# A change to a kernel

A Trainium2 kernel in raw Bass. Each change is traced through the code before it is run; then its result is given, and at the end why.

## The inputs

From the reference program:

~~~python
D_MODEL = 1024
BATCH = 1
SEQ = 512
DEPTH = 2
GRID_W = 64
CTX_LEN = 256
D_MIX = D_MODEL
GROUP_W = D_MIX // 4
HEAD_DIM = 64
NA_HEADS = GROUP_W // HEAD_DIM
NA_WIN_ROWS = 8
NA_WIN_COLS = 16
CONV_CH = GROUP_W
CONV_K = 31
GQA_Q_HEADS = GROUP_W // HEAD_DIM
GQA_KV_HEADS = GQA_Q_HEADS // 2
DIFF_HEADS = 4
DIFF_QK_DIM = GROUP_W // (2 * DIFF_HEADS)
DIFF_V_DIM = 2 * DIFF_QK_DIM
N_EXPERTS = 16
D_EXPERT = D_MODEL
EC_CAPACITY_FACTOR = 2
Q_BLOCK = 128
ROPE_BASE = 10000.0
EPS = 1e-6
IN_SPLITS = (
    NA_HEADS * HEAD_DIM, NA_HEADS * HEAD_DIM, NA_HEADS * HEAD_DIM,
    2 * CONV_CH,
    GQA_Q_HEADS * HEAD_DIM, GQA_KV_HEADS * HEAD_DIM, GQA_KV_HEADS * HEAD_DIM,
    2 * DIFF_HEADS * DIFF_QK_DIM, 2 * DIFF_HEADS * DIFF_QK_DIM, DIFF_HEADS * DIFF_V_DIM,
)
D_IN = sum(IN_SPLITS)
IN_OFFSETS = tuple(int(v) for v in np.cumsum(IN_SPLITS)[:-1])
kernel_name = "hybrid_parallel_group_diffusion_block"
~~~

The reference program's inputs, by name, type and shape:

~~~text
x: float32 [1, 512, 1024]
c: float32 [1, 1024]
ctx: float32 [1, 256, 1024]
c_ctx: float32 [1024]
norm1_g: float32 [2, 1024]
w_mod: float32 [2, 1024, 6144]
b_mod: float32 [2, 6144]
w_in: float32 [2, 1024, 2560]
na_rpb: float32 [2, 4, 15, 31]
conv_dw_w: float32 [2, 31, 256]
conv_dw_b: float32 [2, 256]
conv_ln_g: float32 [2, 256]
conv_ln_b: float32 [2, 256]
conv_pw_w: float32 [2, 256, 256]
conv_pw_b: float32 [2, 256]
gqa_qn_g: float32 [2, 64]
gqa_kn_g: float32 [2, 64]
diff_lq1: float32 [2, 32]
diff_lk1: float32 [2, 32]
diff_lq2: float32 [2, 32]
diff_lk2: float32 [2, 32]
diff_norm_g: float32 [2, 64]
w_out: float32 [2, 1024, 1024]
norm2_g: float32 [2, 1024]
w_router: float32 [2, 1024, 16]
w_gate: float32 [2, 16, 1024, 1024]
w_up: float32 [2, 16, 1024, 1024]
w_down: float32 [2, 16, 1024, 1024]
final_g: float32 [1024]
~~~

## The kernel

This version passes the check below. Parts that the changes do not touch are left out, as marked.

~~~python
from contextlib import ExitStack
import math
import numpy as np
import concourse.bass as bass
from concourse import mybir
F32 = mybir.dt.float32
I32 = mybir.dt.int32
U32 = mybir.dt.uint32
ALU = mybir.AluOpType
ACT = mybir.ActivationFunctionType
AX = mybir.AxisListType
P = 128
D = 1024
KD = D // P
LAT, CTX = 512, 256
TOK = LAT + CTX
TL, TC = LAT // P, CTX // P
LAYERS = 2
# ... lines 19 to 24 left out
E = 16
# ... lines 26 to 28 left out
BLK = 512
MOD_BLOCKS = 6 * D // BLK
IN_BLOCKS = 5
OUT_BLOCKS = D // BLK
PAIRS = E // 2
# ... lines 34 to 37 left out
for _name, _n in (("router", KD * E), ("b_mod", 96), ("norm1", 16), ("norm2", 16), ("taps", 2 * TAPS), ("dw_b", 2), ("ln_g", 2),
                  ("ln_b", 2), ("pw_b", 2), ("qn", 1), ("kn", 1), ("dn", 1), ("lam", 4 * DQ),
# ... lines 40 to 45 left out
for _name, _n in (("ident", P), ("ones_d", P), ("ones_c", P), ("ones_h", P), ("swap32", P), ("swap16", P),
                  ("mask", GRID_W), ("eps", 1), ("pick", 4)):
# ... lines 48 to 60 left out
TA_AT = TAB_AT + 4 * LAT
TB_AT = TA_AT + TOK
# ... lines 63 to 65 left out
EX_AT = PT_AT + N_PT * 2 * TOK
# ... lines 67 to 88 left out
def program(nc, a, out):
    ctx = ExitStack()
    with ctx:
# ... lines 92 to 102 left out
        mod = sb("mod", [P, LAYERS, 48, 2])
# ... lines 104 to 109 left out
        rows_l = ctx.enter_context(nc.sbuf_tensor("rows_l", [P, PAIRS], I32))
        rows_c = ctx.enter_context(nc.sbuf_tensor("rows_c", [64, PAIRS], I32))
# ... lines 112 to 115 left out
        ps = ctx.enter_context(nc.psum_tensor("ps", [P, 8, 512], F32))
# ... lines 117 to 154 left out
        slot_l, gate_l, gate_c = view(SLOT_AT, PAIRS), view(SLOT_AT + 8, E), view(SLOT_AT + 24, PAIRS)
        slot_c = view(SLOT_AT + 32, PAIRS)
# ... lines 157 to 163 left out
        MOD_TOK = {"start": [view(EX_AT + 3 * TOK + i * 256, 256) for i in range(4)], "in": [view(TA_AT, 256), view(TB_AT, 256)],
                   "context": [view(MODC_AT + i * 256, 256) for i in range(2)],
# ... lines 166 to 174 left out
        names = ("loaded x_loaded stored cond_tanh cond_done mod_mm mod_cp mod_pk mod_ev self0 gain_done lam_dot lam_exp fin_mm fin_sq "
                 "fin_root fin_rinv fin_out y_zero iota_ld y_back e_addl e_addc").split()
        sig = {n: ctx.enter_context(nc.semaphore(n)) for n in names}
# ... lines 178 to 188 left out
        per_layer = "tap e_clear u_st e_s e_g e_xmm e_xev e_gu e_tanh e_h e_dn e_y e_sc e_acc self".split()
# ... lines 190 to 194 left out
            for n in per_layer:
                sig[n, l] = ctx.enter_context(nc.semaphore(f"{n}_{l}"))
        def parts_of(l, second=False):
            both = [(0, LAT, 0), (LAT, CTX, 1)]
            return both[:1] if (l and second) else both
        IN_ORDER = (1, 2, 0, 3, 4)
# ... lines 201 to 212 stand in the diff
                at[key] = n_at
                n_at += 1
            at["exp", l] = n_at
            n_at += 12 * PAIRS
        LAST_7 = at["exp", 0] + max(j for j, s in enumerate(EXP_SLOTS[0]) if s == 7)
        FILLS = KD + KD // 2
# ... lines 219 to 223 left out
        for l in range(LAYERS):
            assert len(STREAMS[l]) == len(SLOTS[l])
            for s in [*SLOTS[l], *(EXP_SLOTS[l] * (12 * PAIRS))[:12 * PAIRS]]:
# ... lines 227 to 237 left out
        P_STEPS = [("blk", 0), v[0], v[1], ("mod", 4), v[2], ("pick", 4), v[3], ("mod", 5), v[4], ("pick", 5), v[5],
                   ("t", 4), ("t", 5)]
        P_STEPS += [("blk", 1), ("t", 6), ("mod", 6), ("t", 7), ("pick", 6), ("mod", 7), ("pick", 7), ("t", 8), ("t", 9)]
        P_STEPS += [("blk", 2)] + [("t", i) for i in (0, 1, 2, 3)]
        P_STEPS += [("blk", 3), ("t", 10), ("c_mean",)] + values(1)[:3] + [("c_sq",)] + values(1)[3:5] + [("c_var",)]
        P_STEPS += values(1)[5:] + [("t", 11), ("c_tanh",), ("t", 12), ("c_pw", 0), ("hn_sq", 0), ("hn_sq", 1)]
        P_STEPS += [("blk", 4), ("t", 13), ("hn", 0), ("c_pw", 1), ("t", 14), ("hn", 1), ("hn_sq", 2)]
# ... lines 245 to 251 stand in the diff
        def t_width(l, kind):
            return TOK if (l == 0 or kind == "k") else LAT
        HN_BANK = (4, 4, 6)
        HN = [(4, "q"), (5, "q"), (6, "k")]
        ROPE = [(7, "swap16", 2), (8, "swap16", 2), (9, "swap16", 2), (10, "swap16", 2),
                (4, "swap32", 0), (5, "swap32", 0), (6, "swap32", 0)]
# ... lines 258 to 306 left out
        def bias_table(l):
            return slots[slot_of[at["bias", l]]].rearrange("p k n -> p (k n)")[:, 0:4 * BIAS_DR * GRID_W]
        def pair_at(x):
            return 4.0 / 3.0 * x
        def fill_at(f):
            q, j, _ = f
# ... lines 313 to 319 stand in the diff
            sp.dma_start(cond[:], a["cond"]).then_inc(sig["loaded"], 16)
            sp.dma_start(const[:], a["const"]).then_inc(sig["loaded"], 16)
            sp.dma_start(small[:], a["small"]).then_inc(sig["loaded"], 16)
            def fill(n, src):
                s = slot_of[n]
                if turn_of[n]:
                    sp.wait_ge(used[s], turn_of[n])
                dst = slots[s]
                if n == at["bias", 0] or n == at["bias", 1]:
                    dst = dst.rearrange("p k n -> p (k n)")[:, 0:4 * BIAS_DR * GRID_W]
                sp.dma_start(dst, src).then_inc(filled[s], 16)
            sp.dma_start(h[:], a["x"]).then_inc(sig["x_loaded"], 16)
            for l in range(LAYERS):
                for key in STREAMS[l]:
                    if key == ("mod", MOD_R[0]):
                        sp.wait_ge(sig["dn_sq", 0], 1)
                    if key[0] == "mod":
                        fill(at[key], a["w_mod"][key[1] // MOD_BLOCKS, key[1] % MOD_BLOCKS])
                    elif key[0] == "bias":
                        fill(at[key], a["rpb"][l])
                    elif key[0] == "in":
                        fill(at[key], a["w_in"][l, IN_ORDER[key[2]]])
                    else:
# ... lines 343 to 348 stand in the diff
                        sp.wait_ge(sig["dn_sq", l], since("dn_sq", l) + 1)
                    elif j < 9 and s == 6:
                        sp.wait_ge(sig["u_st", l], 16 * (TL + (TC if l == 0 else 0)))
                    elif j < 9 and s == 7:
                        sp.wait_ge(sig["ut_ev", l], since("ut_ev", l) + 2 * (TL + (TC if l == 0 else 0)))
                    fill(at["exp", l] + j, a["w_exp"][l, j // 12, j % 12])
            for k in range(KD):
                sp.wait_ge(sig["fin_out"], k + 1)
                sp.dma_start(out[:, k, :], u[:, k, 0:LAT]).then_inc(sig["stored"], 16)
            sp.wait_ge(sig["stored"], 16 * KD)
        @block.tensor
        def _(pe):
# ... lines 361 to 369 left out
            def pay():
                while owed:
                    release(owed.pop(0))
            def mod_products(m, bank):
                w = ready(at["mod", m])
                if m in MOD_LATE:
                    pe.wait_ge(sig["mod_ev"], m)
                elif m >= MOD_R[2]:
                    pe.wait_ge(sig["mod_cp"], m - 1)
                elif m >= 4:
                    pe.wait_ge(sig["mod_ev"], m - 1)
                for k in range(KD):
                    for c in range(2):
                        g = 2 * c + k % 2
                        mm = pe.matmul(ps[32 * g:32 * g + 32, bank, 0:256], cond_w[:, k, :],
                                       w[:, k, 256 * c:256 * c + 256], start=k < 2, stop=k >= KD - 2,
                                       tile_position=(0, 32 * g))
                mm.then_inc(sig["mod_mm"], 1)
                pay()
                owed.append((at["mod", m], sig["mod_mm"], m + 1))
            def mod_pick(m, bank, tok, c0=256):
                pe.wait_ge(sig["mod_cp"], m + 1)
                for x in range(2):
                    mm = pe.matmul(ps[:, bank, c0 + 4 * x:c0 + 4 + 4 * x], tok[:, P * x:P * x + P], cst("pick"),
                                   start=True, stop=True)
                mm.then_inc(sig["mod_pk"], 1)
            def modulation(ms):
                for m in ms:
                    mod_products(m, mod_bank(m))
                    if m > ms[0]:
                        mod_pick(m - 1, mod_bank(m - 1), MOD_TOK["start"][(m - 1) % 4])
                pay()
                mod_pick(ms[-1], mod_bank(ms[-1]), MOD_TOK["start"][ms[-1] % 4])
# ... lines 403 to 410 left out
            for l in range(LAYERS):
                if l == 0:
                    norm_sum("n1", l, parts_of(l))
                    pe.wait_ge(sig["cond_done"], 1)
                    modulation(range(4))
# ... lines 416 to 420 left out
                for step in P_STEPS:
# ... lines 422 to 429 left out
                    elif what == "t":
# ... lines 431 to 441 left out
                        pay()
                        now = (at["in", l, blk], sig["t_mm", l], since("t_mm", l) + nt)
                    elif what == "v":
# ... lines 445 to 459 left out
                        pay()
                        now = (at["in", l, blk], sig["v_mm", l], since("v_mm", l) + nv)
                    elif what == "mod" and l == 0:
                        mod_products(step[1], 6 + step[1] % 2)
                    elif what == "pick" and l == 0:
                        mod_pick(step[1], 6 + step[1] % 2, MOD_TOK["in"][step[1] % 2])
# ... lines 466 to 514 left out
                            pe.wait_ge(sig["rp_done", l], since("rp_done", l) + i - 1)
                        if i >= 4:
                            pe.wait_ge(sig["hn_done", l], since("hn_done", l) + i - 3)
                        pe.matmul(ps[:, 2 * (i % 2), :], cst(perm), qk[:, tile, 0:LAT], start=True,
                                  stop=True).then_inc(sig["rp_mm", l], 1)
                pay()
# ... lines 521 to 537 stand in the diff
                        qt, kt, rows, _ = sources(kind, g)
                        if i:
                            pe.wait_ge(s["s_max"], s0["units"] + 2 * i)
                        q0 = P * t if where == "lat" else LAT + P * t
                        if where == "lat":
                            cuts = [(0, LAT, TOK, LAT), (1, CTX, TOK, 2 * LAT), (0, 0, LAT, 0), (1, 0, CTX, TOK)]
# ... lines 544 to 569 left out
                    elif what == "values":
# ... lines 571 to 577 left out
                        for x, kt in enumerate(ktiles):
                            for e in range(2):
                                p, y = at_l.heads[h0 + e]
                                v0 = sources(*at_l.pairs[p][:2])[3][y]
                                c0 = P * (len(ktiles) * e + x)
                                mm = pe.matmul(ps[64 * e:64 * e + 64, 7, 0:P], val[:, kt, v0:v0 + HD], pt[:, i % N_PT, c0:c0 + P],
# ... lines 584 to 597 stand in the diff
                        mm = pe.matmul(ps[:, 2 * i + c, 0:n], cst("ones_h"), ex[:, i, t0:t0 + n], start=True, stop=True)
                    mm.then_inc(sig["dn_mm", l], 1)
                pe.wait_ge(sig["c_y", l], since("c_y", l) + 1)
                for i in range(KD):
                    blk, ct = i // 4, i % 4
                    if ct == 0:
# ... lines 604 to 613 left out
                    pay()
                    if ct == 3:
                        owed.append((at["out", l, blk], sig["o_mm", l], since("o_mm", l) + i + 1))
                pay()
# ... lines 618 to 624 left out
                pay()
                if l == 0:
                    pe.wait_ge(sig["o_ev", l], KD)
                    for m in MOD_N:
                        mod_products(m, 4 + m % 2)
                    pay()
                    for m in MOD_N:
                        mod_pick(m, 4 + m % 2, MOD_TOK["out"][m % 2])
# ... lines 633 to 648 left out
                if l == 0:
                    pe.wait_ge(sig["mod_ev"], MOD_R[0])
# ... lines 651 to 665 left out
                if both:
                    for m in MOD_R:
                        mod_products(m, 6 + m % 2)
                        if m > MOD_R[0]:
                            mod_pick(m - 1, 2, MOD_TOK["out"][(m - 1) % 2], 8 * (m - 1 - MOD_R[0]))
                    pay()
                    mod_pick(MOD_R[-1], 2, MOD_TOK["out"][MOD_R[-1] % 2], 8 * (MOD_R[-1] - MOD_R[0]))
                pe.wait_ge(sig["r_rank", l], since("r_rank", l) + 1)
                for x in range(4 if both else 2):
# ... lines 675 to 681 stand in the diff
                    for g in groups:
                        pe.wait_ge(sig["e_xev", l], cnt * 4 + max(g - 1, 0))
                        for y in range(2):
                            d0 = P * (2 * g + y)
                            mm = pe.transpose(ps[:, 6 + g % 2, XW * y:XW * y + P], xt[:, d0:d0 + P], cst("ident"))
                            if both:
                                mm = pe.transpose(ps[:, 6 + g % 2, XW * y + P:XW * y + 192], xc[0:64, d0:d0 + P],
                                                  cst("ident", 64)[:, 0:64])
                        mm.then_inc(sig["e_xmm", l], 1)
                NI = 3 if both else 2
                DN = 3 * 2 if both else 2 * 2
# ... lines 693 to 715 left out
                def y_fill(n):
                    if n == 0:
                        pe.wait_ge(sig["y_back"], 16 * (TL + TC))
                        pe.wait_ge(sig["e_xev", l], 4 * PAIRS)
                    if n >= 2:
                        pe.wait_ge(sig["e_acc", l], n - 1)
                    for x in range(4):
                        dt, t = (n, x) if n < KD else (2 * (n - KD) + x // 2, TL + x % 2)
                        mm = pe.transpose(ps[:, 6 + n % 2, P * x:P * x + P], y_back[:, t, P * dt:P * dt + P], cst("ident"))
# ... lines 725 to 730 stand in the diff
                        pe.wait_ge(sig["e_xev", l], pp * 8 + (half_p + 1) * 4)
                        n0 = at["exp", l] + 12 * (2 * pp + half_p)
                        held = []
                        ht0 = pp * (2 * NI) + (l * 3 * PAIRS + NI * half_p)
                        def tokens(k, i):
                            x0 = (0, 64, 128, 160)[i]
                            return xe[buf][:, k, x0:x0 + (64 if i < 2 else 32)]
                        def hidden(k, i):
                            return he[i][:, k, :] if i < 2 else he[2][:, k, 32 * (i - 2):32 * (i - 2) + 32]
                        def transpose_h(i):
                            pe.wait_ge(sig["e_h", l], pp * (2 * NI) + NI * half_p + i + 1)
# ... lines 742 to 744 left out
                        for x in range(4):
                            half, gu = x // 2, x % 2
                            w = []
                            for e in range(2):
                                n = n0 + 2 * x + e
                                w.append(ready(n))
                                if both and x == 0:
                                    pe.wait_ge(sig["e_y", l], pp * (2 * DN) + (DN * half_p + 4 + e))
                                mm = block_products(e, 2 * e + gu, 256 * half, tokens, w)
                                mm.then_inc(sig["e_gu", l], 1)
                                if not both:
                                    held = [(n, sig["e_gu", l], pp * 16 + 8 * half_p + 2 * x + e + 1)]
                            if x == 3:
                                transpose_h(0)
                            if both:
                                if x == 0:
                                    pe.wait_ge(sig["e_y", l], pp * (2 * DN) + (DN * half_p + 6))
                                mm = block_products(2, 4 + gu, 256 * half, tokens, w)
                                mm.then_inc(sig["e_cgu"], 1)
                                held = [(n0 + 2 * x + e, sig["e_cgu"], pp * 8 + 4 * half_p + x + 1) for e in range(2)]
                        dn = 0
                        for dh in range(2):
                            w = []
                            for i in range(NI):
# ... lines 769 to 774 left out
                                dn += 1
                                count = pp * (2 * DN) + DN * half_p + dn
                                if i == 2:
                                    held = [(n0 + 8 + 2 * dh + e, sig["e_dn", l], count) for e in range(2)]
                                elif not both:
                                    held = [(n, sig["e_dn", l], count)]
                                if dn == 1:
                                    for ii in range(1, NI):
                                        transpose_h(ii)
                                    if not both:
# ... lines 785 to 803 stand in the diff
                if both:
                    pe.wait_ge(sig["e_s", l], 1)
                    pe.wait_ge(sig["e_y", l], DN * PAIRS + DN // 2)
                    for dt in range(KD):
                        if dt == KD // 2:
                            pe.wait_ge(sig["e_y", l], DN * (PAIRS + 1))
# ... lines 810 to 820 left out
        def _(act):
            act.wait_ge(sig["loaded"], 48)
            act.activation(cond_t[:], cond[:], ACT.Tanh, scale=0.5).then_inc(sig["cond_tanh"], 1)
            def mod_copy(m, bank, tok):
                act.wait_ge(sig["mod_mm"], m + 1)
                act.activation(tok, ps[:, bank, 0:256], ACT.Copy).then_inc(sig["mod_cp"], 1)
            def norm(which, l, parts):
# ... lines 828 to 844 left out
                act.activation(ex[:, 2, 0:t1], bank2(0, t1), ACT.Sqrt, bias=cst("eps")).then_inc(sig[which + "_root", l], 1)
                if which == "n1" and l == 0:
                    for m in range(4):
                        mod_copy(m, mod_bank(m), MOD_TOK["start"][m])
                if which == "n2" and l == 0:
                    for m in MOD_N:
                        mod_copy(m, 4 + m % 2, MOD_TOK["out"][m % 2])
                sh = 0 if which == "n1" else 24
                for t0, n, c in parts:
                    for k in range(KD):
                        act.wait_ge(sig[which + "_pre", l], since(which + "_pre", l) + KD * c + k + 1)
                        act.activation(u[:, k, t0:t0 + n], u[:, k, t0:t0 + n], ACT.Identity,
                                       bias=mod[:, l, sh + k, c:c + 1]).then_inc(sig[which + "_u", l], 1)
            for l in range(LAYERS):
# ... lines 859 to 867 left out
                for step in P_STEPS:
# ... lines 869 to 896 left out
                    elif what == "c_var":
                        act.wait_ge(sig["c_var", l], since("c_var", l) + 1)
                        act.activation(tmp[2][:, 0:wc], bank2(6, wc), ACT.Sqrt,
                                       bias=cst("eps")).then_inc(sig["c_root", l], 1)
# ... lines 901 to 907 left out
                    elif what == "c_pw":
                        co = step[1]
                        act.wait_ge(sig["c_pw", l], since("c_pw", l) + co + 1)
                        act.activation(conv_y[:, co, 0:wc], bank2(6, wc), ACT.Identity, scale=0.5,
                                       bias=sm(l, "pw_b")[:, co:co + 1]).then_inc(sig["c_out", l], 1)
# ... lines 913 to 916 left out
                    elif what == "hn":
# ... lines 918 to 920 left out
                        act.activation(hn_tmp[i][:, 0:wd], bank2(HN_BANK[i], wd), ACT.Sqrt,
                                       bias=cst("eps")).then_inc(sig["hn_root", l], 1)
# ... lines 923 to 925 left out
                steps = [(u // 2 + 1.86 + 0.01 * (u % 2), "exp", u) for u in range(2 * len(at_l.pairs))]
                steps += [(fill_at(f) + 5.01, "turned", i) for i, f in enumerate(at_l.fills) if f[2] == "ACT"]
                steps += [(pair_at(q) + 7.61, "out", q) for q in range(len(at_l.quads))]
                for _, what, i in sorted(steps):
                    if what == "exp":
                        kn = TOK if at_l.pairs[i // 2][2] == "lat" else CTX
                        act.wait_ge(s["s_max"], s0["units"] + i + 1)
                        act.activation(ex[:, i % N_EX, 0:kn], ex[:, i % N_EX, 0:kn], ACT.Exp, scale=-1.0,
                                       bias=negmax[:, i % 16:i % 16 + 1],
# ... lines 935 to 951 left out
                for i in range(2):
                    act.wait_ge(sig["dn_mm", l], since("dn_mm", l) + i + 1)
                    act.activation(ex[:, i, 0:wc], bank2(2 * i, wc), ACT.Sqrt, bias=cst("eps")).then_inc(sig["dn_root", l], 1)
# ... lines 955 to 959 left out
                for x in range(2 * nt):
# ... lines 961 to 966 left out
                    act.wait_ge(sig["ut_mm", l], since("ut_mm", l) + x + 1)
                    act.activation(utok[:, x // 2, 512 * (x % 2):512 * (x % 2) + 512], ps[:, 4 + x % 2, :],
                                   ACT.Copy).then_inc(sig["ut_ev", l], 1)
                    if x % 2:
                        act.wait_ge(sig["ut_ev", l], since("ut_ev", l) + x + 1)
# ... lines 972 to 978 stand in the diff
                xe, he, h_tok = xe_of[l], he_of[l], h_tok_of[l]
                def take_gather(buf, cnt, groups=range(4)):
                    for g in groups:
                        act.wait_ge(sig["e_xmm", l], cnt * 4 + g + 1)
                        act.activation(xe[buf][:, 2 * g:2 * g + 2, :],
                                       ps[:, 6 + g % 2, 0:2 * XW].rearrange("p (a b) -> p a b", b=XW),
                                       ACT.Copy).then_inc(sig["e_xev", l], 1)
                NI = 3 if both else 2
                DN = 3 * 2 if both else 2 * 2
                act.wait_ge(sig["ut_ev", l], since("ut_ev", l) + 2 * nt)
                take_gather(0, 0)
                if both:
                    act.sem_inc(sig["e_y", l], DN)
                for pp in range(PAIRS // 2):
                    for half_p in range(2):
                        def tanh(i):
                            if i < 2:
                                act.wait_ge(sig["e_gu", l], pp * 16 + 8 * half_p + 5 + i)
                            else:
                                act.wait_ge(sig["e_cgu"], pp * 8 + 4 * half_p + 3)
                            act.activation(h_tok[i], ps[:, 2 * i, :], ACT.Tanh, scale=0.5).then_inc(sig["e_tanh", l], 1)
                        def h_transposed(i):
                            act.wait_ge(sig["e_ht"], pp * (2 * NI) + (l * 3 * PAIRS + NI * half_p + i + 1))
# ... lines 1002 to 1006 left out
                        def take_y(dh, i):
                            act.wait_ge(sig["e_dn", l], pp * (2 * DN) + DN * half_p + (DN // 2) * dh + i + 1)
                            final = both and 2 * pp + half_p + 1 == PAIRS
                            if both and dh == 0 and i == 0 and not final:
                                act.wait_ge(sig["e_addl"], pp * 64 + 32 * half_p)
                            elif both and dh == 0 and i == 2 and not final:
                                act.wait_ge(sig["e_addc"], pp * 64 + 32 * half_p)
                            elif not both:
                                act.wait_ge(sig["e_sc", l], pp * 16 + 8 * half_p)
# ... lines 1016 to 1035 left out
                            last.then_inc(sig["e_y", l], 1)
# ... lines 1037 to 1041 left out
                            h_transposed(0)
                        take_y(0, 0)
                        for i in range(1, NI):
                            h_transposed(i)
                        more = 2 * pp + half_p + 1 < PAIRS
                        if more:
# ... lines 1048 to 1056 stand in the diff
                if k >= 2:
                    act.wait_ge(sig["fin_mm"], k - 1)
                act.activation(ex[:, k % 2, 0:LAT], h[:, k, 0:LAT], ACT.Square).then_inc(sig["fin_sq"], 1)
            act.wait_ge(sig["fin_mm"], KD)
            act.activation(ex[:, 2, 0:LAT], ps[:, 0, :], ACT.Sqrt, bias=cst("eps")).then_inc(sig["fin_root"], 1)
        @block.vector
        def _(dve):
# ... lines 1064 to 1086 left out
            def mod_copy(m, bank, tok):
                dve.wait_ge(sig["mod_mm"], m + 1)
                dve.tensor_copy(tok, ps[:, bank, 0:256]).then_inc(sig["mod_cp"], 1)
            def mod_add(m, bank, l, j, c0=256):
                dve.wait_ge(sig["mod_pk"], m + 1)
                dve.tensor_tensor(mod[:, l, bass.ds(j * 4, 4), :].rearrange("p (c x) d -> p x c d", x=2),
                                  ps[:, bank, c0:c0 + 8].rearrange("p (x c d) -> p x c d", x=2, c=2),
                                  bm[:, l, bass.ds(j * 4, 4), :].rearrange("p (c x) d -> p x c d", x=2),
                                  ALU.add).then_inc(sig["mod_ev"], 1)
            def modulation(ms):
                for m in ms:
                    if m >= 4:
                        mod_copy(m, mod_bank(m), MOD_TOK["start"][m % 4])
                    mod_add(m, mod_bank(m), m // MOD_BLOCKS, m % MOD_BLOCKS)
            def make_gain(l, i):
                g = sm(l, ("norm1", "norm2")[i]).rearrange("p (k c) -> p k c", c=2)
                dve.scalar_tensor_tensor(gain[:, i, :, :], mod[:, l, 24 * i + 8:24 * i + 16, :], 1.0, g, ALU.add,
                                         ALU.mult).then_inc(sig["gain_done"], 1)
                dve.wait_ge(sig["gain_done"], 2 * l + i + 1)
# ... lines 1106 to 1117 left out
            for l in range(LAYERS):
                me = ("self", l)
                if l == 0:
# ... lines 1121 to 1123 left out
                    modulation(range(4))
                    dve.wait_ge(sig["mod_ev"], 4)
                make_gain(l, 0)
                if l:
                    make_gain(l, 1)
                norm("n1", l, parts_of(l), inverted=l == 0)
                link(dve.tensor_scalar(qn_s[:, 0:1], sm(l, "qn"), HD ** -0.5, None, ALU.mult), me)
                link(dve.tensor_scalar(qn_s[:, 1:2], sm(l, "dn"), 1.0 - LAM_INIT[l], None, ALU.mult), me)
                if l == 0:
                    steps = [x for x in P_STEPS if x[0] in ("mod", "pick")]
                    for what, m in steps:
                        if what == "mod":
                            mod_copy(m, 6 + m % 2, MOD_TOK["in"][m % 2])
                        else:
                            mod_add(m, 6 + m % 2, 0, m)
# ... lines 1139 to 1201 left out
                head_norm(0)
                head_norm(1)
                dve.wait_ge(sig["tables", l], since("tables", l) + 16)
                dve.wait_ge(sig["c_out", l], since("c_out", l) + 2)
                rotate(0)
                head_norm(2)
# ... lines 1208 to 1217 stand in the diff
                last_biased = max(p for p, x in enumerate(at_l.pairs) if x[0] == "N" and x[2] == "lat")
                n_self = [s0["own"]]
                def own(ins):
                    n_self[0] += 1
                    ins.then_inc(s["self"], 1)
                    dve.wait_ge(s["self"], n_self[0])
                steps = [(u // 2 + 1.05 + 0.01 * (u % 2), "top", u) for u in range(2 * len(at_l.pairs))]
                for p, (kind, _, _, _) in enumerate(at_l.pairs):
# ... lines 1226 to 1232 stand in the diff
                        kind, g, where, t = at_l.pairs[p]
                        dst, low = ex[:, i % N_EX, :], negmax[:, i % 16:i % 16 + 1]
                        src = unit_psum(where, x)
                        dve.wait_ge(s["s_mm"], s0["pairs"] + p + 1)
                        if i >= N_EX:
                            before = i - N_EX
# ... lines 1239 to 1254 left out
                        if i == 2 * last_biased + 1:
                            dve.wait_ge(s["s_max"], s0["units"] + i + 1)
                            dve.sem_inc(used[slot_of[at["bias", l]]], 1)
# ... lines 1258 to 1271 left out
                            dve.wait_ge(s["s_exp"], s0["units"] + 2 * p + x + 1)
                            dve.reciprocal(rsum[:, c:c + 1], sums[:, c:c + 1]).then_inc(s["s_rec"], 1)
                    elif what == "turned":
                        q, j, _ = at_l.fills[i]
                        dve.wait_ge(s["t_mm"], s0["fills"] + i + 1)
                        if q >= N_PT:
# ... lines 1278 to 1286 stand in the diff
                    link(dve.reciprocal(ex[:, i, 0:wc], ex[:, i, 0:wc]), me)
                    dve.scalar_tensor_tensor(u[:, 6 + i, 0:wc], u[:, 6 + i, 0:wc], qn_s[:, 1:2], ex[:, i, 0:wc], ALU.mult,
                                             ALU.mult).then_inc(sig["dn_done", l], 1)
                for i in range(KD):
                    dve.wait_ge(sig["o_mm", l], since("o_mm", l) + i + 1)
                    for t0, n, c in parts_of(0)[:2 - l]:
                        last = dve.scalar_tensor_tensor(h[:, i, t0:t0 + n], ps[:, 4 + 2 * (i % 2) + c, 0:n],
                                                        mod[:, l, 16 + i, c:c + 1], h[:, i, t0:t0 + n], ALU.mult, ALU.add)
                    last.then_inc(sig["o_ev", l], 1)
                    if 0 < i < KD - 1:
                        wd = TOK if l == 0 else LAT
                        if i > 1:
                            dve.wait_ge(sig["n2_add", l], since("n2_add", l) + i - 1)
# ... lines 1300 to 1305 stand in the diff
                        mod_add(m, 4 + m % 2, 1, m - MOD_BLOCKS)
                nt = TL + (TC if l == 0 else 0)
                dve.wait_ge(sig["r_grp", l], since("r_grp", l) + 1)
                dve.tensor_copy(rt[0:16 * nt, :], ps[0:16 * nt, 2, 0:256]).then_inc(sig["r_cpy", l], 1)
                dve.wait_ge(sig["r_mm", l], since("r_mm", l) + 1)
# ... lines 1311 to 1348 left out
                if both:
                    for m in MOD_R:
                        mod_add(m, 2, 1, m - MOD_BLOCKS, 8 * (m - MOD_R[0]))
# ... lines 1352 to 1359 left out
                if both:
                    for e in range(2):
                        part = slice(32 * e, 32 * e + 32)
                        dve.tensor_copy(slot_c[part, :], ps[part, 3, 2 * tk + 32 + e:2 * tk + 48:2])
                else:
                    dve.wait_ge(sig["iota_ld"], 32)
# ... lines 1366 to 1371 stand in the diff
                for pp in range(PAIRS // 2):
                    for half_p in range(2):
                        if not both:
                            dve.wait_ge(sig["e_sc", l], (pp * 2 + half_p) * 8)
                            dve.tensor_scalar(s_lat, iota, slot_l[:, bass.ds(pp * 2 + half_p, 1)], None,
                                              ALU.is_equal).then_inc(sig["e_s", l], 1)
                        for i in range(NI):
                            dve.wait_ge(sig["e_tanh", l], pp * (2 * NI) + NI * half_p + i + 1)
                            dve.scalar_tensor_tensor(h_tok[i], h_tok[i], 1.0, ps[:, 2 * i, :], ALU.add,
                                                     ALU.mult).then_inc(sig["tap", l], 1)
                            dve.wait_ge(sig["tap", l], pp * (2 * NI) + (2 * TAPS + NI * half_p + i + 1))
                            if i < 2:
                                dve.wait_ge(sig["e_gu", l], pp * 16 + 8 * half_p + 7 + i)
                            else:
                                dve.wait_ge(sig["e_cgu"], pp * 8 + 4 * half_p + 4)
                            gate = gate_l[:, bass.ds(pp * 4 + 2 * half_p + i, 1)] if i < 2 else gate_c[:, bass.ds(pp * 2 + half_p, 1)]
                            dve.scalar_tensor_tensor(h_tok[i], h_tok[i], gate, ps[:, 2 * i + 1, :], ALU.mult,
                                                     ALU.mult).then_inc(sig["e_h", l], 1)
                        if both and 2 * pp + half_p + 1 == PAIRS:
                            dve.wait_ge(sig["iota_ld"], 16)
                            dve.tensor_scalar(s_of[0], iota_of[0], slot_l[:, PAIRS - 1:PAIRS], None, ALU.is_equal)
                            dve.tensor_scalar(s_ctx[0:64, :], iota_of[0][0:64, 0:CTX], slot_c[0:64, PAIRS - 1:PAIRS], None,
                                              ALU.is_equal).then_inc(sig["e_s", l], 1)
                        for dt in range(0 if both else KD):
                            dve.wait_ge(sig["e_sc", l], pp * 16 + 8 * half_p + dt + 1)
                            dve.scalar_tensor_tensor(h[:, dt, 0:LAT], ps[:, 6 + dt % 2, :], mod[:, l, 40 + dt, 0:1],
                                                     h[:, dt, 0:LAT], ALU.mult, ALU.add).then_inc(sig["e_acc", l], 1)
                def add_to(dt, c, src):
                    t0, n = ((0, LAT), (LAT, CTX))[c]
                    return dve.scalar_tensor_tensor(h[:, dt, t0:t0 + n], src, mod[:, l, 40 + dt, c:c + 1], h[:, dt, t0:t0 + n],
# ... lines 1402 to 1416 left out
                dve.wait_ge(sig["e_acc", l], FILLS + KD if both else 8 * PAIRS)
# ... lines 1418 to 1424 left out
        def _(pool):
            for l in range(LAYERS):
# ... lines 1427 to 1434 left out
                n = at["bias", l]
# ... lines 1436 to 1455 left out
                def take_rows(n):
                    p = n % PAIRS
                    if n:
                        pool.wait_ge(sig["e_xmm", l], 4 * n)
                    pool.indirect_dma_start(xt, None, u_rows[:, :], bass.IndirectOffsetOnAxis(rows_l[:, p:p + 1], 0)
                                            ).then_inc(sig["e_g", l], 16)
                    if both:
                        pool.indirect_dma_start(xc[0:64, :], None, u_rows[:, :], bass.IndirectOffsetOnAxis(rows_c[:, p:p + 1], 0)
                                                ).then_inc(sig["e_g", l], 16)
                def add_rows(p):
                    for e in range(2):
                        pool.wait_ge(sig["e_y", l], 6 * (p + 1) + 4 + e)
# ... lines 1468 to 1471 left out
                    for e in range(2):
                        pool.wait_ge(sig["e_y", l], 6 * (p + 1) + 6)
# ... lines 1474 to 1481 left out
                for p in range(PAIRS - 1):
# ... lines 1483 to 1485 left out
                if both:
                    pool.wait_ge(sig["e_xmm", l], 4 * PAIRS)
                    pool.dma_start(iota_of[0], a["iota"]).then_inc(sig["iota_ld"], 16)
                    pool.wait_ge(sig["e_addl"], 32 * (PAIRS - 1))
                    pool.wait_ge(sig["e_addc"], 32 * (PAIRS - 1))
# ... lines 1491 to 1493 left out
def constants():
# ... lines 1495 to 1510 left out
    put("pick", (p[:, None] // 64 == np.arange(4)[None, :] // 2) & (p[:, None] % 32 == np.arange(4)[None, :] % 2))
# ... lines 1512 to 1522 left out
def kernel(x, c, ctx, c_ctx, norm1_g, w_mod, b_mod, w_in, na_rpb, conv_dw_w, conv_dw_b, conv_ln_g, conv_ln_b,
# ... lines 1524 to 1527 left out
    L = LAYERS
# ... lines 1529 to 1554 left out
    put("dn", np.tile(np.asarray(diff_norm_g), (1, 2)))
# ... lines 1556 to 1559 left out
    g, up, dn = blocks(w_gate), blocks(w_up), blocks(w_down)
    gate_up = np.stack([g, up], 3).reshape(L, PAIRS, 2, 2, 2, P, KD, BLK)
    gate_up = np.moveaxis(gate_up, 2, 4).reshape(L, PAIRS, 8, P, KD, BLK)
    dn = np.moveaxis(dn.reshape(L, PAIRS, 2, 2, P, KD, BLK), 2, 3).reshape(L, PAIRS, 4, P, KD, BLK)
    w_exp = np.concatenate([gate_up, dn], 2)
    del g, up, dn, gate_up
# ... lines 1566 to 1590 left out
~~~

## The check

Each version is built for the chip and then run in the instruction-level simulator with its race detector on. The run must end, and the outputs must be finite and agree with the reference within bounds. A version can fail by a data race, a semaphore race, a deadlock, NaN or inf, wrong values, a read of memory that it has not written, or a refusal by the build. The simulator fills memory that was never written with NaN and refuses most reads of bytes that still belong to an earlier tile.

## Change 1, to the kernel above

~~~diff
--- before.py
+++ after.py
@@ -201,12 +201,11 @@
         MOD_C = MOD_BLOCKS
         STREAM = [("mod", m) for m in range(4)] + [("in", 0, 0)] + [("mod", m) for m in (4, 5)]
         STREAM += [("in", 0, 1)] + [("mod", m) for m in (6, 7)] + [("in", 0, b) for b in (2, 3, 4)]
-        STREAM += [("mod", m) for m in range(8, MOD_BLOCKS)]
-        STREAM += [("bias", 0)] + [("mod", MOD_C + m) for m in range(4)]
-        STREAM += [("out", 0, 0), ("out", 0, 1)] + [("mod", m) for m in range(MOD_C + 4, 2 * MOD_BLOCKS)]
+        STREAM += [("bias", 0)] + [("mod", m) for m in range(8, 13)]
+        STREAM += [("out", 0, 0), ("out", 0, 1)] + [("mod", m) for m in range(13, 2 * MOD_BLOCKS)]
         STREAMS = [STREAM, [("in", 1, b) for b in range(IN_BLOCKS)] + [("bias", 1)] + [("out", 1, b) for b in range(OUT_BLOCKS)]]
-        EXP_SLOTS = ((4, 5, 3, 0, 6, 7, 2, 1) * 10 + (4, 5, 3, 0, 6, 2, 1) * 2 + (4, 5), (0, 4, 5, 2, 3, 1, 8, 6, 7))
-        SLOTS = [[0, 1, 2, 3] * 4 + [0, 1] + [2, 3, 0, 2, 3, 0, 2, 1, 4, 5, 3, 0, 2, 1], [0, 2, 3, 1, 0, 2, 3, 1]]
+        EXP_SLOTS = ((2, 3, 6, 7, 1, 4, 5, 0) * 10 + (2, 3, 6, 1, 4, 5, 0) * 2 + (2, 3), (0, 4, 5, 2, 3, 1, 8, 6, 7))
+        SLOTS = [[0, 1, 2, 3] * 3 + [0, 1, 2, 3, 0, 2, 3, 0, 2, 3, 1, 4, 5, 0, 2, 3, 1, 4, 5, 0], [0, 2, 3, 1, 0, 2, 3, 1]]
         at, n_at = {}, 0
         for l in range(LAYERS):
             for key in STREAMS[l]:
@@ -245,7 +244,7 @@
         P_STEPS += [values(2)[0], ("hn", 2), ("rope", 0)]
         for v, ropes in zip(values(2)[1:], ((1,), (2,), (3,), (4, 5), (6,))):
             P_STEPS += [v] + [("rope", i) for i in ropes]
-        MOD_N, MOD_R = range(MOD_C + 4, MOD_C + 6), range(MOD_C + 6, 2 * MOD_BLOCKS)
+        MOD_N, MOD_R, MOD_G = range(13, 15), range(15, 21), range(21, 2 * MOD_BLOCKS)
         UT_FIRST = 4
         def place(kind, i):
             return max(n for n, x in enumerate([x for x in P_STEPS if x[0] == kind]) if x[1] == i)
@@ -313,7 +312,7 @@
             return pair_at(q) + 4.0 / 9.0 * j
         def mod_bank(m):
             return 2 + m if m < 4 else 6 + m % 2
-        MOD_LATE = range(MOD_C, MOD_C + 4)
+        MOD_LATE = range(8, 13)
         block = ctx.enter_context(nc.Block())
         @block.sync
         def _(sp):
@@ -343,6 +342,8 @@
                         fill(at[key], a["w_out"][l, key[2]])
                 for j in range(12 * PAIRS):
                     s = slot_of[at["exp", l] + j]
+                    if l == 0 and j == 2:
+                        sp.wait_ge(sig["e_g", 0], 32)
                     if s == 8 and j < 9:
                         sp.wait_ge(sig["n2_pre", l], since("n2_pre", l) + KD)
                     if l and j < 9 and s in (4, 5):
@@ -521,17 +522,15 @@
                 release(now)
                 pe.wait_ge(sig["hn_root", l], since("hn_root", l) + 3)
                 pe.wait_ge(sig["v_ev", l], since("v_ev", l) + nv)
-                if l == 0:
-                    modulation(range(8, MOD_BLOCKS))
                 pe.wait_ge(sig["rp_add", l], since("rp_add", l) + 7)
                 if l == 0:
-                    pe.wait_ge(sig["mod_ev"], MOD_BLOCKS)
+                    pe.wait_ge(sig["mod_ev"], MOD_LATE[0])
                 at_l, s, s0 = A[l], at_sem, A[l].base
                 steps = [(p - 0.57, "scores", p) for p in range(len(at_l.pairs))]
                 steps += [(fill_at(f) + 2.54, "turn", i) for i, f in enumerate(at_l.fills)]
                 steps += [(pair_at(q) + 4.8, "values", q) for q in range(len(at_l.quads))]
                 if l == 0:
-                    steps += [(32.3 + 3 * x, "mod", x) for x in range(4)] + [(33.3 + 3 * x, "pick", x) for x in range(4)]
+                    steps += [(32.3 + 2.5 * x, "mod", x) for x in range(5)] + [(33.3 + 2.5 * x, "pick", x) for x in range(5)]
                 for _, what, i in sorted(steps):
                     if what == "scores":
                         kind, g, where, t = at_l.pairs[i]
@@ -584,14 +583,14 @@
                                                start=x == 0, stop=x == len(ktiles) - 1, tile_position=(0, 64 * e))
                         mm.then_inc(s["o_mm"], 1)
                     elif what == "mod":
-                        mod_products(MOD_C + i, 2)
+                        mod_products(MOD_LATE[i], 2)
                     elif what == "pick":
-                        mod_pick(MOD_C + i, 2, MOD_TOK["context"][i % 2])
+                        mod_pick(MOD_LATE[i], 2, MOD_TOK["context"][i % 2])
                 pay()
                 pe.wait_ge(s["o_ev"], s0["quads"] + len(at_l.quads))
                 wp = parts_of(0)[:2 - l]
                 if l == 0:
-                    pe.wait_ge(sig["mod_ev"], MOD_C + 4)
+                    pe.wait_ge(sig["mod_ev"], MOD_N[0])
                 for i in range(2):
                     pe.wait_ge(sig["dn_sq", l], since("dn_sq", l) + i + 1)
                     for t0, n, c in wp:
@@ -675,7 +674,14 @@
                     mm = pe.transpose(ps[:, 3, tk * x:tk * x + tk], rk[0:tk, x, :], cst("ident", tk)[:, 0:tk])
                 mm.then_inc(sig["r_ptr", l], 1)
                 pe.wait_ge(sig["ut_ev", l], since("ut_ev", l) + 2 * nt)
-                pe.wait_ge(sig["mod_ev"], 2 * MOD_BLOCKS)
+                if both:
+                    for m in MOD_G:
+                        mod_products(m, 6 + m % 2)
+                        if m > MOD_G[0]:
+                            mod_pick(m - 1, 4, MOD_TOK["out"][(m - 1) % 2], 8 * (m - 1 - MOD_G[0]))
+                    pay()
+                    mod_pick(MOD_G[-1], 4, MOD_TOK["out"][MOD_G[-1] % 2], 8 * (MOD_G[-1] - MOD_G[0]))
+                pe.wait_ge(sig["mod_cp"], 2 * MOD_BLOCKS)
                 xe, he, h_tok = xe_of[l], he_of[l], h_tok_of[l]
                 def gather(buf, cnt, groups=range(4)):
                     pe.wait_ge(sig["e_g", l], (cnt + 1) * (32 if both else 16))
@@ -725,6 +731,7 @@
                     mm.then_inc(sig["e_sc", l], 1)
                 gather(0, 0)
                 pe.wait_ge(sig["r_slot", l], since("r_slot", l) + 1)
+                pe.wait_ge(sig["mod_ev"], 2 * MOD_BLOCKS)
                 for pp in range(PAIRS // 2):
                     for half_p in range(2):
                         buf, pair = half_p, 2 * pp + half_p
@@ -785,19 +792,23 @@
                                         pe.wait_ge(sig["e_acc", l], (pp * 2 + half_p) * 8)
                                     if pair + 1 < PAIRS:
                                         gather(1 - buf, pair + 1, range(2))
+                                if dn == 3 and pair + 1 < PAIRS and not both:
+                                    gather(1 - buf, pair + 1, range(2, 4))
                                 if both and pair + 1 == PAIRS:
                                     for n in FILLS_AT[dn - 1]:
                                         y_fill(n)
-                        if pair + 1 < PAIRS:
+                        if pair + 1 < PAIRS and both:
                             gather(1 - buf, pair + 1, range(2, 4))
                         while held:
                             release(held.pop(0))
                         if both:
                             continue
                         pe.wait_ge(sig["e_s", l], pp * 2 + half_p + 1)
-                        pe.wait_ge(sig["e_y", l], pp * (2 * DN) + DN * half_p + DN)
+                        pe.wait_ge(sig["e_y", l], DN * pair + DN // 2)
                         pe.wait_ge(sig["e_xev", l], min(pair + 2, PAIRS) * 4)
                         for dt in range(KD):
+                            if dt == KD // 2:
+                                pe.wait_ge(sig["e_y", l], DN * pair + DN)
                             pe.wait_ge(sig["e_acc", l], pp * 16 + half_p * 8 + max(dt - 1, 0))
                             pe.matmul(ps[:, 6 + dt % 2, :], yl[:, P * dt:P * dt + P], s_lat, start=True,
                                       stop=True).then_inc(sig["e_sc", l], 1)
@@ -972,7 +983,7 @@
                         act.dma_start(u_rows[P * (x // 2):P * (x // 2) + P, :], utok[:, x // 2, :]).then_inc(sig["u_st", l], 16)
                 both = l == 0
                 if both:
-                    for m in MOD_R:
+                    for m in (*MOD_R, *MOD_G):
                         act.wait_ge(sig["mod_pk"], m - 1)
                         mod_copy(m, 6 + m % 2, MOD_TOK["out"][m % 2])
                 XW = 192 if both else P
@@ -1048,9 +1059,11 @@
                             take_gather(1 - half_p, pp * 2 + half_p + 1, range(2))
                         for i in range(1, NI):
                             take_y(0, i)
+                        if more and not both:
+                            take_gather(1 - half_p, pp * 2 + half_p + 1, range(2, 4))
                         for i in range(NI):
                             take_y(1, i)
-                        if more:
+                        if more and both:
                             take_gather(1 - half_p, pp * 2 + half_p + 1, range(2, 4))
             for k in range(KD):
                 act.wait_ge(sig["e_acc", LAYERS - 1], 8 * (PAIRS - 1) + k + 1)
@@ -1208,10 +1221,6 @@
                 dve.wait_ge(sig["hn_done", l], since("hn_done", l) + 3)
                 for i in range(1, len(ROPE)):
                     rotate(i)
-                if l == 0:
-                    modulation(range(8, MOD_BLOCKS))
-                    dve.wait_ge(sig["mod_ev"], MOD_BLOCKS)
-                    make_gain(0, 1)
                 at_l, s, s0 = A[l], at_sem, A[l].base
                 dve.wait_ge(sig["c_y", l], since("c_y", l) + 1)
                 bt = bias_table(l).rearrange("p (h n) -> p h n", h=4)
@@ -1226,7 +1235,7 @@
                     steps += [(p + 2.31, "inverse", (p, 0))] if kind == "D" else [(p + 1.43 + 0.01 * i, "inverse", (p, i)) for i in range(2)]
                 steps += [(fill_at(f) + 4.76, "turned", i) for i, f in enumerate(at_l.fills) if f[2] == "DVE"]
                 if l == 0:
-                    steps += [(33.6 + 3 * x, "mod", x) for x in range(4)] + [(34.6 + 3 * x, "pick", x) for x in range(4)]
+                    steps += [(33.6 + 2.5 * x, "mod", x) for x in range(5)] + [(34.6 + 2.5 * x, "pick", x) for x in range(5)]
                 for _, what, i in sorted(steps, key=lambda x: x[0]):
                     if what == "top":
                         p, x = i // 2, i % 2
@@ -1278,9 +1287,9 @@
                             dve.wait_ge(s["o_mm"], s0["quads"] + q - N_PT + 1)
                         dve.tensor_copy(pt[:, q % N_PT, 512 * j:512 * j + 512], ps[:, 3 + i % 4, :]).then_inc(s["t_dve"], 1)
                     elif what == "mod":
-                        mod_copy(MOD_C + i, 2, MOD_TOK["context"][i % 2])
+                        mod_copy(MOD_LATE[i], 2, MOD_TOK["context"][i % 2])
                     elif what == "pick":
-                        mod_add(MOD_C + i, 2, 1, i)
+                        mod_add(MOD_LATE[i], 2, MOD_LATE[i] // MOD_BLOCKS, MOD_LATE[i] % MOD_BLOCKS)
                 wc = TOK if l == 0 else LAT
                 for i in range(2):
                     dve.wait_ge(sig["dn_root", l], since("dn_root", l) + i + 1)
@@ -1300,6 +1309,9 @@
                         dve.wait_ge(sig["n2_sq", l], since("n2_sq", l) + i + 1)
                         dve.tensor_tensor(ex[:, 3, 0:wd], ex[:, 3, 0:wd], ex[:, i % 2, 0:wd], ALU.add).then_inc(sig["n2_add", l], 1)
                 dve.wait_ge(sig["o_ev", l], since("o_ev", l) + 8)
+                if l == 0:
+                    dve.wait_ge(sig["mod_ev"], MOD_N[0])
+                    make_gain(0, 1)
                 norm("n2", l, parts_of(l, True))
                 if l == 0:
                     for m in MOD_N:
@@ -1366,6 +1378,8 @@
                 dve.tensor_copy(gate_l, ps[:, 3, tk:tk + E]).then_inc(sig["r_slot", l], 1)
                 dve.wait_ge(sig["r_slot", l], since("r_slot", l) + 1)
                 if l == 0:
+                    for m in MOD_G:
+                        mod_add(m, 4, 1, m - MOD_BLOCKS, 8 * (m - MOD_G[0]))
                     dve.wait_ge(sig["mod_ev"], 2 * MOD_BLOCKS)
                 NI = 3 if both else 2
                 h_tok = h_tok_of[l]
~~~

### Trace

1. Hunks in order.
 - Stream: `STREAM`, `EXP_SLOTS[0]` and `SLOTS[0]` are rewritten, changing fill order and weight slots.
 - Ranges: `MOD_N` = 13..14, `MOD_R` = 15..20, new `MOD_G` = 21..23, `MOD_LATE` = 8..12.
 - SP: waits `e_g` of layer 0 >= 32 before expert fill j = 2.
 - PE: `modulation(range(8, 12))` goes; five blocks run in bank 2 during attention, spacing 2.5.
 - PE: `MOD_G` products in banks 6/7, picks in bank 4, then a wait on `mod_cp`; the `mod_ev` wait moves behind `gather(0, 0)`.
 - PE layer 1: gather groups 2, 3 after dn 3; the `e_y` wait is split by halves.
 - ACT: copies `MOD_G`; layer 1 evacuates groups 2, 3 earlier.
 - DVE: mirrors these, and moves `make_gain(0, 1)` to before norm n2.

2. Table lengths. The stream has 4+1+2+1+2+3+1+5+2+11 = 32 entries; `SLOTS[0]` has 12+20 = 32. `EXP_SLOTS[0]` has 80+14+2 = 96 = 12*8. The largest j in `LAST_7` becomes 75 where it was 77; slot 7 still has ten turns, and both indices lie in pair 6.

3. Slots by index: in4 12→0, bias 13→1, mod8..12 14..18→2,3,0,2,3, out 19,20→0,2, mod13 21→3, mod14 22→1, mod15..23 23..31→4,5,0,2,3,1,4,5,0. Could a fill wait for a release that comes later than its own use? mod11 needs mod8's slot, paid by mod9's `pay()`. mod12 needs mod9's, paid at mod10. out0 needs mod10's, paid at mod11; out1 needs mod11's, paid at mod12. mod13 needs mod12's, paid after the steps. mod14 needs the bias, released by `dve.sem_inc(used[slot_of[at["bias", l]]], 1)`. mod19 and mod20 need mod13 and mod14; mod21, 22, 23 need mod15, 16, 17, all paid within the `MOD_R` loop. No cycle.

4. Slots 4 and 5 are first used by mod15 and mod16. The guard `key == ("mod", MOD_R[0])` is now mod15, exactly the first slot 4 entry, so `dn_sq` still comes first. Expert slots 6 and 7 first occur at j = 2 and 3, inside `j < 9`, so the `u_st` and `ut_ev` waits apply.

5. Does the SP wait on `e_g` >= 32 deadlock? All mod weights, index 31 included, are issued before it, so PE can finish `MOD_G`. `take_rows(0)` supplies 16 + 16, and `if n:` skips its `e_xmm` wait. The later rows wait for `e_xmm`, which follows the PE wait on the first 32. The first lines of Pool's block are left out; nothing printed makes them depend on expert weights. Closed.

6. Attention blocks. Latent scores span 1536 columns, banks 0 to 2. With 32 latent pairs, scores of pair 32 sit at 31.43 and wait `s_max` for 64 units, so bank 2 is drained before mod8 at 32.3. Pair ordering itself is in left-out lines; the start 32.3 is unchanged. mod8 waits `mod_ev` >= 8, mod12 waits >= 12: each product waits for the preceding add. Picks wait `mod_cp` >= m+1, so the bank is not read and written together.

7. Is the tighter spacing a cycle? PE mod x at 32.3+2.5x needs the DVE pick at 32.1+2.5x. A DVE top at p+1.05 needs scores at p-0.57, 1.62 earlier; DVE turned steps need PE 2.22 earlier. PE pick at 33.3+2.5x needs the DVE copy at 33.6+2.5x, and DVE work before that needs PE only up to about 32. An inverse at p+1.43 needs ACT at p+1.86, whose out steps need PE values 2.81 before themselves. Scores p wait for tops at p+0.06; a DVE pick earlier than that has its PE pick 1.3 earlier. No cycle in the printed steps.

8. Destination of each add: m // 12 and m % 12 give layer 0 blocks 8..11 and layer 1 block 0. `MOD_N`, `MOD_R`, `MOD_G` give layer 1 blocks 1..11. All 24 once. `make_gain(0, 1)` reads mod columns 32..39, blocks 8 and 9, after `mod_ev` >= 13; gain_done goes 1 to 2 as its wait asks. Block 0's output gate uses blocks 4 and 5, done in the input phase.

9. `MOD_N`: 13 in bank 5, 14 in bank 4; PE waits `o_ev` KD first. Waits 12 and 13 are met. `mod_cp` has two incrementers, DVE up to 12 and ACT from 13; ACT's copy needs `mod_mm` >= 14, and PE issues product 13 after `mod_ev` >= 13, so the DVE copies precede. No semaphore race.

10. `MOD_R`: 15 waits `mod_ev` 14, 16 waits 15, 17 on wait `mod_cp` m-1, meaning m-2 in the same bank is copied. Token buffers: ACT waits `mod_pk` >= m-1, so pick m-2 is done. Pick columns 0..47 as before.

11. `MOD_G`: product 21 in bank 7 waits `mod_cp` 20, so 19 is copied; 22 waits 21; 23 waits 22. Picks 21, 22, 23 go to bank 4 columns 0, 8, 16. The utok transposes used banks 4 and 5 with ACT; `ut_ev` for 2*nt is waited just before. ACT's copy 23 needs `mod_pk` 22, which pick 21 gives. ACT is now held until the router chain reaches `r_ptr`; what follows its loop is `take_gather` and the expert work, so the router does not need it.

12. Gather writes banks 6 and 7: `mod_cp` >= 24 drains both. Experts write banks 0 to 5, with 4 and 5 for context: `mod_ev` >= 24 before the pair loop covers bank 4 (and bank 2). DVE adds need only `r_slot` and `mod_pk`, so the wait is reachable.

13. Is there a bank 4 collision between a DVE add and the next pick? The Trainium skill's PSUM page says a bank and quadrant collide even at different columns. Pick 22 comes behind sixteen 256-column matmuls. Pick 23 waits for ACT's copy of product 23, (172+256)/1.2 or about 357 ns, against a DVE add of about 128 cycles, 133 ns, started after pick 22. No semaphore orders the add against the next pick, so this is timing margin: thin but favourable.

14. The address of `MOD_TOK["out"]` is left out. xe is written only after `e_xmm`, behind pick 23 on PE. Whether Pool's xt touches the tokens cannot be seen.

15. Layer 1 gather. After dn 3, groups 2, 3 wait `e_xev` cnt*4+1 and +2. ACT does take_y(0,0), groups 0, 1, take_y(0,1), groups 2, 3, take_y(1,·). Group 3 needs only groups 0, 1. The `e_acc` wait after dn 1 frees banks 6 and 7. e_xmm order and counts are unchanged.

16. Split `e_y`: pair 0 waits 2, then 4; pair 7 waits 30, then 32. ACT takes dh 0 for both experts first, two increments, and dt 0..3 read columns 0..511, while dh 1 should fill 512..1023; the take_y body is left out, but the layer 0 tail splits at KD//2 alike. The next pair's take_y waits `e_sc` for all eight. Closed.

17. No printed line fails. The riskiest new access is bank 4 and banks 6/7 shared by `MOD_G`, closed by `pe.wait_ge(sig["mod_cp"], 2 * MOD_BLOCKS)` and the later `mod_ev` wait. The remaining risk is the unseen token address and the step 13 margin. The forecast is a pass.

Verdict before the run: it passes the check (chance of passing: 77 in 100).

### Result

The version failed with a data race.

~~~text
PsumBankConflict: PSUM bank conflict (core 0): PE WRITE(ps) and the earlier DVE READ(ps) both use PSUM bank 4, partitions 0-31, and nothing orders them: the earlier instruction is DVE instruction #548 and engine PE is only synchronized with DVE instructions through #526.
Prior Instruction I-15230 : DVE TensorTensor wait:S[mod_pk]>=22 out=[dt.float32@mod_set+168:[[192, 128], [2, 2], [4, 2], [1, 2]]] in=[dt.float32@ps_set+2048:[[4096, 128], [1, 8]], dt.float32@small_set+665:[[930, 128], [2, 2], [4, 2], [1, 2]]] op=AluOpType.add  update:S[mod_ev]++1
Current Instruction I-3061 :  PE Matmult wait:S[mod_cp]>=23 out=[dt.float32@ps_set+2056:[[4096, 128], [1, 4]]] in=[dt.float32@const_set+833:[[837, 128], [1, 4]], dt.float32@arena_set+18432:[[22016, 128], [1, 128]]] start_tensor_calc=True stop_tensor_calc=True tile_size=(128, 128) tile_position=(0, 0) 
~~~

## Trying a fix

Step 13 names this fault. PE's matmul to `ps_set+2056`, waiting `mod_cp` >= 23, is pick 22; DVE #548, waiting `mod_pk` >= 22, is add 21 reading bank 4. The PSUM rule needs order, not margin. DVE must wait for every pick sharing the bank; `MOD_R` has the same printed shape.

~~~diff
--- before.py
+++ after.py
@@ -1360,4 +1360,5 @@
                 last.then_inc(sig["r_rows", l], 1)
                 if both:
+                    dve.wait_ge(sig["mod_pk"], MOD_G[0])
                     for m in MOD_R:
                         mod_add(m, 2, 1, m - MOD_BLOCKS, 8 * (m - MOD_R[0]))
@@ -1379,4 +1380,5 @@
                 dve.wait_ge(sig["r_slot", l], since("r_slot", l) + 1)
                 if l == 0:
+                    dve.wait_ge(sig["mod_pk"], 2 * MOD_BLOCKS)
                     for m in MOD_G:
                         mod_add(m, 4, 1, m - MOD_BLOCKS, 8 * (m - MOD_G[0]))
~~~

Waiting for `mod_pk` 21 and 24 puts each group's adds after its last pick. Products in both groups need ACT copies or adds already done, never an add of their own group, so no cycle appears. PE's `mod_ev` wait of 24 still keeps the experts off bank 4. The unseen address of `MOD_TOK["out"]` against Pool's gathered rows remains the main risk of a second race, and no count changes. Chance of passing: 76 in 100.

The patched version passed the check.

The run confirms that ordered adds clear the race; the patched version was not run on a chip. The bank 4 wait cures the fault and gives up the overlap of adds 21 and 22 with later picks. No run tested the `MOD_R` wait alone, and no race was reported there; whether that wait adds an order rests on left-out router lines. "DVE must wait for every pick" is too strong: in `MOD_G`, holding picks 22 and 23 for `mod_ev` >= 22 and 23 would order them too. The same waits in `MOD_R` could deadlock, since its adds stand behind router steps that may need PE's work after the picks.

## Why change 1 failed

The Trainium skill's PSUM page decides: two engines must not use one bank and quadrant together, even at different columns. It measures `PSUM_COLLISION`, status 1004 and wrong reads on trn2, so a run on a chip is at risk of both whenever the two overlap. How often they would overlap here was not run. Before the change, blocks 21 to 23 were picked into bank 2 before PE's `r_rank` wait; left-out router lines likely ordered their adds.

The trace in hindsight. Step 13 found the right pair and the missing edge, "No semaphore orders the add against the next pick", then dismissed it as "timing margin: thin but favourable". The check asks for an ordering, and elapsed time supplies none. Even the margin was unfounded: it assumed that the add starts as soon as its pick completes. The printed DVE code puts the adds behind `dve.wait_ge(sig["r_slot", l], since("r_slot", l) + 1)`, so they can start late and meet pick 22 or 23.

Step 17 then named `mod_cp` >= 24 and the later `mod_ev` wait as closing the bank. Both stand after the last pick, so neither protects an add from a pick. Comparing `mod_pick`'s only wait, `mod_cp`, and `mod_products`' wait in `MOD_G`, also `mod_cp`, with `mod_add`'s only wait, `mod_pk`, showed this before the run. The patched version supplies the edge on the DVE side.

Step 9 also simplified: ACT makes copies 0 to 3, DVE 4 to 12, and ACT those from 13 on. Its conclusion stands.

To carry over. When several matmul results are packed into disjoint columns of one PSUM bank and another engine drains them one by one, find the semaphore that orders each drain against the next write to the same bank and quadrant. A margin computed from instruction durations does not count as that order.
